# A change to a kernel

A Trainium2 kernel in Tile. Each change is traced through the code before it is run; then its result is given, and at the end why.

## The inputs

From the reference program:

~~~python
D_MODEL = 1024
BATCH = 1
SEQ = 512
DEPTH = 2
N_MIXERS = 2
N_A = (DEPTH + 1) // 2
N_B = DEPTH // 2
N_SUB = 3
D_FF = 2816
FFN_RES = 0.5
EPS = 1e-6
MLA_HEADS = 16
Q_LORA = 384
KV_LORA = 256
QK_NOPE = 64
QK_ROPE = 32
V_HEAD = 64
ROPE_THETA = 10000.0
Q_BLOCK = 128
DIL_GROUPS = ((128, 1), (512, 4), (2048, 16))
N_GROUPS = 3
DIL_HEADS = 16
DIL_HEAD_DIM = 64
DIL_BLOCK = 128
DIL_WIDTH = DIL_HEADS * DIL_HEAD_DIM
N_BUCKETS = 32
MAX_DISTANCE = 2048
kernel_name = "hybrid_mla_dilated_macaron"
_drawn_inputs = setup_inputs
def setup_inputs(seed: int = 0) -> dict:
    key = jax.random.key(seed)
    ks = jax.random.split(key, 20)
    D = D_MODEL
    nrm = lambda k, shape, fan: jax.random.normal(k, shape, jnp.float32) * fan ** -0.5
    return {
        "x": jax.random.normal(ks[0], (BATCH, SEQ, D), jnp.float32),
        "c": jax.random.normal(ks[1], (BATCH, D), jnp.float32),
        "norm_pre": 1.0 + 0.05 * jax.random.normal(ks[2], (DEPTH, N_SUB, D), jnp.float32),
        "norm_post": 1.0 + 0.05 * jax.random.normal(ks[3], (DEPTH, N_SUB, D), jnp.float32),
        "w_mod": nrm(ks[4], (DEPTH, D, N_SUB * 3 * D), D) * 0.5,
        "b_mod": 0.02 * jax.random.normal(ks[5], (DEPTH, N_SUB * 3 * D), jnp.float32),
        "ffn_w_gate": nrm(ks[6], (DEPTH, 2, D, D_FF), D),
        "ffn_w_up": nrm(ks[7], (DEPTH, 2, D, D_FF), D),
        "ffn_w_down": nrm(ks[8], (DEPTH, 2, D_FF, D), D_FF),
        "mla_w_in": nrm(ks[9], (N_A, D, Q_LORA + KV_LORA + QK_ROPE), D),
        "mla_q_norm": 1.0 + 0.05 * jax.random.normal(ks[10], (N_A, Q_LORA), jnp.float32),
        "mla_w_q_up": nrm(ks[11], (N_A, Q_LORA, MLA_HEADS * (QK_NOPE + QK_ROPE)), Q_LORA),
        "mla_kv_norm": 1.0 + 0.05 * jax.random.normal(ks[12], (N_A, KV_LORA), jnp.float32),
        "mla_w_kv_up": nrm(ks[13], (N_A, KV_LORA, MLA_HEADS * (QK_NOPE + V_HEAD)), KV_LORA),
        "mla_w_o": nrm(ks[14], (N_A, MLA_HEADS * V_HEAD, D), MLA_HEADS * V_HEAD),
        "dil_w_in": nrm(ks[15], (N_B, D, N_GROUPS * 3 * DIL_WIDTH), D),
        "dil_w_o": nrm(ks[16], (N_B, DIL_WIDTH, D), DIL_WIDTH),
        "rel_bias": 0.5 * jax.random.normal(ks[17], (N_BUCKETS, N_GROUPS * DIL_HEADS), jnp.float32),
    }
def setup_inputs(seed=0):
    import zlib
    import numpy as np
    out = dict(_drawn_inputs(seed))
    spreads = {}
    factors = {'mla_q_norm': 8.0, 'mla_kv_norm': 3.641}
    for name, (base, spread) in spreads.items():
        noise = np.random.default_rng([zlib.crc32(name.encode()), seed]).standard_normal(out[name].shape)
        drawn = base * np.exp(spread * noise) if base else spread * noise
        out[name] = __import__('jax').numpy.asarray(drawn.astype(out[name].dtype))
    for name, factor in factors.items():
        out[name] = (out[name] * factor).astype(out[name].dtype)
    return out
~~~

## The kernel

This version passes the check below. Parts that the changes do not touch are left out, as marked.

~~~python
from contextlib import ExitStack
import concourse.bass as bass
import concourse.tile as tile
from concourse import mybir
from concourse.masks import make_identity
F32 = mybir.dt.float32
F32R = mybir.dt.float32r
AF = mybir.ActivationFunctionType
ALU = mybir.AluOpType
PSUM = bass.MemoryType.PSUM
P = 128
SEQ = 512
D = 1024
# ... lines 14 to 36 stand in the diff
    def __init__(self, parts):
        self.parts = [x.rearrange("p (k c) -> p k c", c=P) for x in parts]
    def __getitem__(self, at):
        rows, k, cols = at
        return self.parts[k // 4][rows, k % 4, cols]
class Trunk:
    def __init__(self, ctx, tc, a):
        self.ctx, self.tc, self.nc, self.a = ctx, tc, tc.nc, a
        nc = tc.nc
        self.cp = ctx.enter_context(tc.tile_pool(name="const", bufs=1))
        self.ring = ctx.enter_context(tc.tile_pool(name="ring", bufs=SLOTS))
        self.sl = ctx.enter_context(tc.tile_pool(name="sl", bufs=SLICES))
# ... lines 49 to 57 stand in the diff
        small = self.cp.tile([P, 144 + 48 + 48 + 5], F32, name="small")
        nc.sync.dma_start(small, a["small"])
        self.bmod = small[:, 0:144].rearrange("p (l n k) -> p l n k", l=2, n=9)
        self.gpre = small[:, 144:192].rearrange("p (l n k) -> p l n k", l=2, n=3)
        self.gpost = small[:, 192:240].rearrange("p (l n k) -> p l n k", l=2, n=3)
        self.glat = small[:, 240:245]
        self.ident = self.cp.tile([P, P], F32, name="ident")
        make_identity(nc, self.ident)
        self.ones = self.cp.tile([P, 1], F32, name="ones")
        nc.vector.memset(self.ones, 1.0)
        self.mhalf = self.cp.tile([P, 4], F32, name="mhalf")
        nc.vector.memset(self.mhalf, -0.5)
        self.A = self.cp.tile([P, 2, 3, KT], F32, name="mA")
        self.S = self.cp.tile([P, 2, 3, KT], F32, name="mS")
        self.G = self.cp.tile([P, 2, 3, KT], F32, name="mG")
    def bank(self, tag="mm"):
        return self.ps.tile([P, SEQ], F32, tag=tag, name=tag)
    def s(self, dtype=F32):
        return self.sl.tile([P, SEQ], dtype, tag="s", name="s")
    def t(self, tag, bufs=2):
        return self.tmp.tile([P, SEQ], F32, tag=tag, name=tag, bufs=bufs)
    def load(self, src):
        n = src.shape[-1]
        raw = self.ring.tile([P, CH], F32, tag="raw", name="raw", bufs=RAW)[:, :n]
        self.nc.sync.dma_start(raw, src)
        return raw
    def weights(self, src, flat=False):
        raw = self.load(src)
        n = src.shape[-1]
        hi = self.ring.tile([P, CH], F32R, tag="whi", name="whi")[:, :n]
        lo = self.ring.tile([P, CH], F32R, tag="wlo", name="wlo")[:, :n]
        self.nc.scalar.activation(hi, raw, AF.Copy)
        for r in (slice(0, n // 2), slice(n // 2, n)):
            self.nc.vector.tensor_tensor(lo[:, r], raw[:, r], f(hi[:, r]), ALU.subtract)
        return [t if flat else t.rearrange("p (k c) -> p k c", c=P) for t in (hi, lo)]
    def weights_sliced(self, src):
        nc = self.nc
        raw = self.load(src)
        hi, lo = [self.s(F32R), self.s(F32R)], [self.s(F32R), self.s(F32R)]
        for j in range(2):
            r = raw[:, j * SEQ : (j + 1) * SEQ]
            nc.scalar.activation(hi[j], r, AF.Copy)
            nc.vector.tensor_tensor(lo[j], r, f(hi[j]), ALU.subtract)
        return [Halves(x) for x in (hi, lo)]
    def mm3(self, out, w, m, first, last):
        mm = self.nc.tensor.matmul
# ... lines 104 to 123 stand in the diff
        t = self.tmp.tile([P, 2], F32, tag="mt", name="mt", bufs=4)
        nc.vector.tensor_tensor_reduce(
            raw, raw, self.cs, 1.0, 0.0, ALU.mult, ALU.add, accum_out=t[:, 0:1]
        )
        self.mod_out(l, n, k, t, lambda out, b: nc.vector.tensor_tensor(out, t[:, 0:1], b, ALU.add))
    def mod_load(self, l, n, k):
        raw = [self.s(), self.s()]
        for j, r in enumerate(raw):
            self.nc.sync.dma_start(r, self.a["w_mod"][l, n, k][:, j * SEQ : (j + 1) * SEQ])
        return raw
    def mod_halves(self, l, n, k, raw):
        nc = self.nc
        t = self.tmp.tile([P, 2], F32, tag="mt", name="mt", bufs=4)
        for j, r in enumerate(raw):
            nc.vector.tensor_tensor_reduce(
# ... lines 139 to 143 left out
                ALU.mult,
                ALU.add,
                accum_out=t[:, j : j + 1],
            )
        self.mod_out(
# ... lines 149 to 152 left out
            lambda out, b: nc.vector.scalar_tensor_tensor(
                out, t[:, 0:1], t[:, 1:2], b, ALU.add, ALU.add
            ),
        )
    def mod_out(self, l, n, k, t, total):
        nc = self.nc
        sub, kind = divmod(n, 3)
        col = slice(k, k + 1)
        b = self.bmod[:, l, n, col]
        if kind == 0:
            total(self.S[:, l, sub, col], b)
            return
        total(t[:, 1:2], b)
        if kind == 1:
            nc.vector.scalar_tensor_tensor(
                self.A[:, l, sub, col], t[:, 1:2], 1.0, self.gpre[:, l, sub, col], ALU.add, ALU.mult
            )
        else:
            res = 1.0 if sub == 1 else 0.5
# ... lines 172 to 177 stand in the diff
                self.mod(*self.todo.pop(0))
# ... lines 179 to 184 stand in the diff
        st, first = st or self.bank("aux"), not st
        for i, s in enumerate(srcs):
            for j in range(n // P):
                self.nc.tensor.matmul(
                    st[:, j : j + 1],
                    s[:, j * P : (j + 1) * P],
                    self.ones,
                    start=first and i == 0 and j == 0,
                    stop=last and i == len(srcs) - 1,
                    skip_group_check=True,
                )
        return st
    def root(self, st, n, width):
        nc = self.nc
        nb = n // P
        with self.tc.high_priority(offset=2 * HOT):
            v = self.tmp.tile([P, 4], F32, tag="ms", name="ms")[:, :nb]
            nc.vector.tensor_scalar(v, st[:, :nb], 1.0 / width, EPS, ALU.mult, ALU.add)
            r = self.tmp.tile([P, 4], F32, tag="rs", name="rs")[:, :nb]
            nc.gpsimd.tensor_tensor(r, v, self.mhalf[:, :nb], ALU.pow)
        return r
    def spread(self, r, n):
        rb = self.bank("aux")
        for j in range(n // P):
            self.nc.tensor.matmul(
                rb[:, j * P : (j + 1) * P],
                r[:, j : j + 1].broadcast_to([P, P]),
                self.ident,
                start=True,
                stop=True,
            )
        return rb[:, :n]
    def sq(self, src, n):
        s = self.t("sq", SB)
        self.nc.scalar.activation(s[:, :n], src, AF.Square)
# ... lines 220 to 254 stand in the diff
            for m in mods:
                raws[m, k] = self.mod_load(*m, k)
# ... lines 257 to 276 stand in the diff
            banks[u] = [self.bank("mm" if 2 * u + g < 4 else "aux") for g in range(2)]
# ... lines 278 to 288 stand in the diff
            elif u:
                feed((u,), (0, 1))
        fold(2)
# ... lines 292 to 387 stand in the diff
    def gate_up_load(self, ft, sliced=False):
        t = self.t
        make = t.weights_sliced if sliced else t.weights
        self.w[ft] = [make(t.a["w_gu"][self.l, self.s, ft, g]) for g in range(2)]
    def gate_up_mm(self, ft, lo, hi, banks, ks):
# ... lines 393 to 395 left out
        for g in range(2):
            for k in ks:
                t.mm3(
# ... lines 399 to 402 left out
                    k == KT - 1,
                )
    def gate_up_out(self, ft, lo, hi, banks):
        t, nc = self.t, self.t.nc
        q = self.group(ft)
        j = ft - GROUPS[q][0]
        if q not in self.g:
            self.g[q] = [[], []]
        if j == len(self.g[q][0]):
            for x in self.g[q]:
                x.append(t.s(F32R))
# ... lines 414 to 418 left out
        nc.vector.tensor_tensor(v, s, banks[1], ALU.mult)
        nc.scalar.activation(ghi, v, AF.Copy)
        eng = nc.gpsimd if n < SEQ and ft < HEAD else nc.vector
        eng.tensor_tensor(glo, v, f(ghi), ALU.subtract)
    def head(self, ft, lo, hi):
# ... lines 424 to 462 stand in the diff
    def push(self, arg, *stages):
        self.live.append([arg, list(stages), 0])
        self.step()
    def step(self):
        for u in reversed(self.live):
            if u[2] == 0 or u[2] >= self.lag:
                u[1].pop(0)(u[0])
            u[2] += 1
        self.live = [u for u in self.live if u[1]]
    def flush(self):
        while self.live:
            self.step()
class Mixer:
# ... lines 476 to 507 stand in the diff
        nc.scalar.activation(hi, src, AF.Copy)
        nc.vector.tensor_tensor(lo, src, f(hi), ALU.subtract)
        self.o[0].append(hi)
        self.o[1].append(lo)
class Mla(Mixer):
    heads = 6
    w_o = "mla_o"
    def head(self, u, lo, hi):
        t, nc = self.t, self.t.nc
        n = hi - lo
        if lo == 0:
            if u == 0:
                self.w, self.lat, self.sq = {}, {}, {}
                self.latn = {}
                self.cos, self.sin, self.mask = [t.s() for _ in range(3)]
                for q, x in enumerate((self.cos, self.sin, self.mask)):
                    nc.sync.dma_start(x, t.a["mla_tab"][q])
            self.w[u] = t.weights(t.a["mla_in"][u])
            self.lat[u] = t.s()
        b = t.bank()[:, :n]
        for k in range(KT):
            t.mm3(
                b, [x[:, k, :] for x in self.w[u]], [x[k][:, lo:hi] for x in t.h], k == 0, k == KT - 1
            )
        lat = self.lat[u][:, lo:hi]
        if u == 2:
            t1, t2 = t.t("u", UB)[:, :n], t.t("u", UB)[:, :n]
            r, s = slice(64, 96), slice(96, 128)
            nc.vector.tensor_tensor(t1[r], b[r], self.cos[r, lo:hi], ALU.mult)
            nc.vector.tensor_tensor(t2[r], b[s], self.sin[s, lo:hi], ALU.mult)
            nc.vector.tensor_tensor(lat[r], t1[r], t2[r], ALU.add)
            return
        nc.scalar.activation(lat, b, AF.Copy)
        self.sq[u, lo] = t.sq(lat, n)
        for us, at in (((0, 1), 0), ((3, 4, 5), 2)):
            if u == us[-1]:
                self.norm(us, at, lo, hi)
    def norm(self, us, at, lo, hi):
        t, nc = self.t, self.t.nc
        n = hi - lo
        rb = t.rms([self.sq[u, lo] for u in us], n, P * len(us))
        for j, u in enumerate(us):
            if lo == 0:
                self.latn[u] = [t.s(F32R) for _ in range(2)]
            hh, hl = [x[:, lo:hi] for x in self.latn[u]]
# ... lines 553 to 593 left out
    def rope(self, g):
# ... lines 595 to 598 left out
        nc.vector.tensor_tensor(t1, b, self.cos, ALU.mult)
        nc.gpsimd.tensor_tensor(t2, t2, self.sin, ALU.mult)
        nc.vector.tensor_tensor(t1, t1, t2, ALU.add)
        for p in range(2):
            q = self.q[2 * g + p] = [t.s() for _ in range(2)]
            for e in range(2):
                r = t1[64 * p + 32 * e : 64 * p + 32 * e + 32]
                if p:
                    nc.gpsimd.tensor_scalar(q[e][64:96], r, 1.0, 0.0, ALU.mult, ALU.add)
                else:
                    nc.scalar.activation(q[e][64:96], r, AF.Copy)
    BESIDE = {
# ... lines 611 to 626 left out
        16: (("key", 2, 1),),
        17: (("query", 2, 1),),
        19: (("key", 3, 0),),
        20: (("rope", 3),),
# ... lines 631 to 639 stand in the diff
        sc = 96.0**-0.5
        if i == 0:
            self.st = t.tmp.tile([P, 4, 6], F32, tag="st", name="st", bufs=3), {}
        st, box = self.st
        q, k = self.q[c], self.k[c]
        def score(i):
            n = (i + 1) * P
            box[i] = []
            for e in range(2):
                s = t.bank()[:, :n]
                nc.tensor.matmul(s, q[e][0:96, i * P : n], k[e][0:96, :n], start=True, stop=True)
                p = (t.t("u", UB) if i % 2 else t.t("sq", SB))[:, :n]
                nm, z = st[:, i, e : e + 1], st[:, i, 2 + e : 3 + e]
                nc.vector.tensor_tensor_reduce(
                    p, s, self.mask[:, SEQ - n :], -sc, 3e38, ALU.add, ALU.min, accum_out=nm
                )
                nc.scalar.activation(p, p, AF.Exp, bias=nm, scale=-1.0, accum_out=z)
                box[i].append(p)
            r = st[:, i, 4:6]
            nc.vector.reciprocal(r, st[:, i, 2:4])
            p = box[i]
            nc.vector.tensor_scalar(p[0], p[0], r[:, 0:1], None, ALU.mult)
            nc.scalar.activation(p[1], p[1], AF.Copy, scale=r[:, 1:2])
        def turn(i):
            n = (i + 1) * P
            tag = "gg" if i % 2 else "silu"
            ps = [t.bank("aux")]
            ys = [t.t(tag)]
            if i < 2:
                ps.append(ps[0][:, n:])
                ys.append(ys[0][:, n:])
            else:
                ps.append(t.bank("aux"))
                ys.append(t.t(tag))
            for e in range(2):
                for j in range(i + 1):
                    r = slice(j * P, (j + 1) * P)
                    nc.tensor.transpose(ps[e][:, r], box[i][e][:, r], t.ident)
            if i < 2:
                nc.vector.tensor_copy(ys[0][:, : 2 * n], ps[0][:, : 2 * n])
            else:
                nc.scalar.activation(ys[0][:, :n], ps[0][:, :n], AF.Copy)
                nc.vector.tensor_copy(ys[1][:, :n], ps[1][:, :n])
            box[i] = ys
        def weigh(i):
            if i == 0:
                box["o"] = t.bank("aux")
# ... lines 687 to 694 left out
                        stop=i == j == 3,
                        skip_group_check=True,
                    )
            if i == 3:
# ... lines 699 to 704 stand in the diff
        self.rope(0)
        self.query(0, 0)
        self.value(0, 0)
        self.value(1, 0)
        for c in range(8):
            for i in range(4):
# ... lines 711 to 723 stand in the diff
    BLOCKS = (
        (0, ((0, 384, 128, 0), (1, 256, 256, 0))),
        (0, ((2, 128, 256, 0), (3, 0, 256, 0))),
        (1, tuple((j, j * P, P, 256) for j in range(4))),
        (2, tuple((j, j * P, P, 384) for j in range(4))),
    )
    def tables(self):
        t, nc = self.t, self.t.nc
        self.tv = t.dram.tile([3, 16, 384], F32, name="tv")
        hot = [t.s() for _ in range(3)]
# ... lines 734 to 736 left out
        for g in range(3):
            nc.sync.dma_start(hot[g][0:33, 0:384], t.a["dil_hot"][g])
            b = t.bank("aux")
# ... lines 740 to 745 left out
    def bias_of(self, h):
# ... lines 747 to 749 left out
        def put(dst, g, cols):
            v = self.tv[g, h]
            rows = dst.shape[0]
            src = bass.AP(tensor=v.tensor, offset=v.offset, ap=[[1, rows], [1, cols]])
            nc.sync.dma_start(dst, src)
# ... lines 755 to 767 left out
    def back(ap):
        step, n = ap.ap[-1]
# ... lines 770 to 786 left out
    def tile(self, p, u, lo, hi):
        t, nc = self.t, self.t.nc
        g, kind = divmod(u, 3)
        n = hi - lo
        if lo == 0:
            self.wt = getattr(self, "wt", {})
            self.wt[p, u] = t.weights(t.a["dil_in"][p, u])
            self.qkv[p, u] = t.s()
        w = self.wt[p, u]
        b = t.bank()[:, :n]
        for k in range(KT):
            t.mm3(b, [x[:, k, :] for x in w], [x[k][:, lo:hi] for x in t.h], k == 0, k == KT - 1)
        dst = self.qkv[p, u]
        runs = (SEQ, P, 32)[g]
        part = runs * n // SEQ
        at = runs * lo // SEQ
        if kind:
            at = runs - at - part
        for q in range(1 if g < 2 else 4):
            if g == 0:
                out, src = dst[:, at : at + part], b
            elif g == 1:
                out = dst.rearrange("p (r l) -> p r l", r=4)[:, :, at : at + part]
                src = self.order(b, 1)
            else:
                out = self.split(dst, 2)[:, q, :, at : at + part]
                src = self.order(b, 2)[:, q]
            if kind:
                src = self.back(src)
            nc.scalar.activation(out, src, AF.Copy)
        turn, self.later = self.later, None
        if turn:
            turn()
        if kind == 2:
            def turn():
                x = t.bank("aux")
                for j in range(4):
                    r = slice(j * P, (j + 1) * P)
                    nc.tensor.transpose(x[:, r], dst[:, r], t.ident)
                v = self.qkv[p, u] = t.s()
                nc.vector.tensor_copy(v, x)
            self.later = turn
    def scores(self, p, u):
        t, nc = self.t, self.t.nc
        if u == 0:
            self.pairs.pop(p - 2, None)
            self.pairs[p] = {
                "bias": [self.bias_of(2 * p + e) for e in range(2)],
                "m": t.tmp.tile([P, 3, 4, 2], F32, tag="dm", name="dm", bufs=2),
                "z": t.tmp.tile([P, 3, 4, 2], F32, tag="dz", name="dz", bufs=2),
                "y": {},
            }
        pair = self.pairs[p]
# ... lines 840 to 843 left out
        at = 0
        for i, k0, n, b0 in blocks:
            for e in range(2):
                rows = slice(64 * e, 64 * e + 64)
# ... lines 848 to 855 left out
        for e in range(2):
            pair["y"][u, e] = y[e]
            at = 0
            for i, k0, n, b0 in blocks:
                c = slice(at, at + n)
                nc.vector.tensor_tensor_reduce(
# ... lines 862 to 868 left out
                    accum_out=pair["m"][:, g, i, e : e + 1],
# ... lines 870 to 898 left out
    def exps(self, p):
        nc = self.t.nc
        pair = self.pairs[p]
        for u, (g, blocks) in enumerate(self.BLOCKS):
            for e in range(2):
                y = pair["y"][u, e]
                at = 0
                for i, k0, n, b0 in blocks:
                    c = y[:, at : at + n]
                    one = slice(e, e + 1)
                    nc.scalar.activation(
# ... lines 910 to 912 left out
                        bias=pair["top"][:, g, i, one],
                        scale=-1.0,
                        accum_out=pair["z"][:, g, i, one],
# ... lines 916 to 935 left out
    TURNS = (
# ... lines 937 to 941 left out
    def turn(self, p, step):
        t, nc = self.t, self.t.nc
        _, tag, pieces, _ = self.TURNS[step]
        y = self.pairs[p]["y"]
        out = self.pairs[p][step] = []
        for e in range(2):
            x = t.t(tag)
            if pieces is None:
                nc.vector.transpose(x, y[3, e])
            else:
                b = t.bank("aux")
                for c, (u, j) in enumerate(pieces):
                    nc.tensor.transpose(
                        b[:, c * P : (c + 1) * P], y[u, e][:, j * P : (j + 1) * P], t.ident
                    )
                n = len(pieces) * P
                nc.vector.tensor_copy(x[:, :n], b[:, :n])
            out.append(x)
    def weigh(self, p, step):
        t, nc = self.t, self.t.nc
        g, _, _, products = self.TURNS[step]
        pair = self.pairs[p]
        if step == 0:
            pair["acc"] = t.bank("aux")
        v = self.qkv[p, 3 * g + 2]
        for nth, (kt, c0, n, at) in enumerate(products):
            for e in range(2):
                rows = slice(64 * e, 64 * e + 64)
                out, rhs = pair["acc"][rows], pair[step][e][:, c0 : c0 + n]
                if g == 0:
                    out = out[:, at : at + n]
                elif g == 1:
                    out = self.order(out, 1)[:, at]
                else:
                    out = self.order(out, 2)[:, at]
                    rhs = rhs.rearrange("p (a l) -> p a l", a=4)
                nc.tensor.matmul(
# ... lines 979 to 981 left out
                    start=step == nth == 0,
                    stop=step == nth == 3,
                    skip_group_check=True,
                )
        if step == 3:
            x = t.s()
            nc.vector.tensor_tensor(x, pair["acc"], pair["r"], ALU.mult)
            self.of.append(x)
    def mix(self, p, step):
        if step < 4:
            self.turn(p, step)
        if step:
# ... lines 994 to 999 stand in the diff
            self.tile(0, u, 0, SEQ)
        for p in range(7):
            for n, u in enumerate(self.ORDER):
                if n < 4:
# ... lines 1004 to 1013 left out
        self.later()
        self.scores(7, 1)
        self.mix(6, 3)
        self.scores(7, 2)
        self.mix(6, 4)
        self.scores(7, 3)
# ... lines 1020 to 1033 stand in the diff
        subs = [{"ffn": Ffn, "mla": Mla, "dil": Dil}[kind](t, l, i) for kind, l, i in plan]
        first = subs[0]
        t.todo = [
            (s.l, 3 * s.i + n, k)
            for s in subs
            for n in ((2,) if s is first else range(3))
            for k in range(KT)
        ]
        t.start(first)
        for s, nxt in zip(subs, subs[1:] + [None]):
            s.rest()
            t.transition(s, nxt)
def bucket(dist):
    import numpy as np
    if dist < 16:
        return dist
    r = np.log(np.float32(dist) / np.float32(16)) / np.float32(np.log(2048 / 16)) * np.float32(16)
    return min(16 + int(np.int32(np.float32(r))), 31)
def layout(i):
    import numpy as np
# ... lines 1054 to 1060 stand in the diff
        np.concatenate(
            [cols(g[k]) for k in ("b_mod", "norm_pre", "norm_post", "mla_kv_norm", "mla_q_norm")],
            axis=1,
        )
    )
    out["c"] = c(g["c"])
    out["w_mod"] = c(g["w_mod"].transpose(0, 2, 1).reshape(2, 9, KT, P, D))
    gu = np.stack([g["ffn_w_gate"], g["ffn_w_up"]], axis=2)
# ... lines 1069 to 1077 stand in the diff
    w = np.concatenate([w[:, 384:640], kr, ks, kr, ks, w[:, :384]], axis=1)
    def tiles(w):
        k, n = w.shape[0] // P, w.shape[1] // P
        return c(w.reshape(k, P, n, P).transpose(2, 1, 0, 3)).reshape(n, P, k * P)
    out["mla_in"] = tiles(w)
    kv = g["mla_w_kv_up"][0].reshape(256, 16, 128)
    q = g["mla_w_q_up"][0].reshape(384, 16, 96)
    kn = tiles(kv[:, :, :64].reshape(256, 1024)).reshape(4, 2, P, 256)
    qn = tiles(q[:, :, :64].reshape(384, 1024)).reshape(4, 2, P, 384)
    qr = tiles(q[:, :, 64:].reshape(384, 512))
# ... lines 1088 to 1094 stand in the diff
    ang = ang.astype(np.float64)
    cos = np.tile(np.cos(ang), (8, 1))
    sin = np.tile(np.concatenate([-np.sin(ang), np.sin(ang)]), (4, 1))
    mask = np.zeros((P, SEQ))
    mask[:, SEQ - P :] = np.where(np.arange(P)[None, :] <= np.arange(P)[:, None], 0.0, -1e30)
# ... lines 1100 to 1106 stand in the diff
    for q, (dil, top, most) in enumerate(((1, 127, 128), (4, 127, 127), (16, 31, 31))):
        for rel in range(most + 1):
            hot[q, bucket(rel * dil), top + rel] = 8.0
            hot[q, 32, top + rel] = 0.0
# ... lines 1111 to 1113 left out
def kernel(**inputs):
    import numpy as np
    import concourse.bacc as bacc
    from concourse.bass_utils import run_bass_kernel_spmd
    arrays = layout(inputs)
    nc = bacc.Bacc("TRN2", target_bir_lowering=False, num_devices=1)
    a = {
# ... lines 1121 to 1129 stand in the diff
~~~

## The check

Each version is built for the chip and then run in the instruction-level simulator with its race detector on. The run must end, and the outputs must be finite and agree with the reference within bounds. A version can fail by a data race, a semaphore race, a deadlock, NaN or inf, wrong values, a read of memory that it has not written, or a refusal by the build. The simulator fills memory that was never written with NaN and refuses most reads of bytes that still belong to an earlier tile. Tile gives a tile its slot at its first write; tiles of one tag take their slots in the order in which the code first writes them, while other ready work may be reordered; a deadlock over slots is found when the kernel is built.

## Change 1, to the kernel above

~~~diff
--- before.py
+++ after.py
@@ -14,23 +14,24 @@
 KT = D // P
 D_FF = 2816
 FT = D_FF // P
-GROUPS = ((0, 8), (8, 7), (15, 7))
+GROUPS = ((0, 5), (5, 6), (11, 5), (16, 6))
 EPS = 1e-6
+PART = 3
 CH = 1024
 RAW = 5
 PUMP = 1
 SLICES = 44
 SLOTS = 6
-TAIL = 6
 KQ = 2
 UB = 4
 SB = 4
 HOT = 400
 HEAD = 3
-SUMS = (5, 2, 1)
-SPARE = (3, 5, 6, 7)
+SPARE = (1, 3, 5, 7)
+TURN = 26
 START = 4
 HT = SEQ // 2
+TT = SEQ // P
 def f(ap):
     return ap.bitcast(F32)
 class Halves:
@@ -49,9 +50,12 @@
         self.tmp = ctx.enter_context(tc.tile_pool(name="tmp", bufs=2))
         self.ps = ctx.enter_context(tc.tile_pool(name="ps", bufs=4, space=PSUM))
         self.dram = ctx.enter_context(tc.tile_pool(name="dr", bufs=1, space=bass.MemoryType.DRAM))
-        self.side, self.due = None, 0
+        self.due = []
         self.todo = []
-        self.x = self.cp.tile([P, KT, SEQ], F32, name="x")
+        self.rows = {}
+        self.x = self.cp.tile([P, TT, D], F32, name="x")
+        for i in range(TT):
+            nc.sync.dma_start(self.x[:, i], a["x"][i])
         self.cs = self.cp.tile([P, D], F32, name="cs")
         nc.sync.dma_start(self.cs, a["c"].broadcast_to([P, D]))
         nc.scalar.activation(self.cs, self.cs, AF.Silu)
@@ -104,20 +108,14 @@
         mm(out, w[0], m[0], start=first, stop=False)
         mm(out, w[0], m[1], start=False, stop=False)
         mm(out, w[1], m[0], start=False, stop=last)
-        self.turn_side()
-    def begin(self, steps):
-        self.side = steps
-        self.due = next(steps)
-    def turn_side(self):
-        self.due -= 1
-        if self.side and self.due <= 0:
-            self.due = next(self.side, 0)
-            if not self.due:
-                self.side = None
-    def finish(self):
-        for _ in self.side or ():
-            pass
-        self.side = None
+        self.count(out.shape[-1] // HT)
+    def after(self, n, step):
+        self.due.append([n, step])
+    def count(self, n):
+        for d in self.due:
+            d[0] -= n
+        while self.due and self.due[0][0] <= 0:
+            self.due.pop(0)[1]()
     def mod(self, l, n, k):
         nc = self.nc
         raw = self.load(self.a["w_mod"][l, n, k])
@@ -172,6 +170,9 @@
             nc.vector.scalar_tensor_tensor(
                 self.G[:, l, sub, col], t[:, 1:2], res, self.gpost[:, l, sub, col], ALU.mult, ALU.mult
             )
+            if k == KT - 1:
+                row = self.rows[l, sub] = self.dram.tile([D], F32, name=f"row{l}{sub}")
+                nc.sync.dma_start(row.rearrange("(k p) -> p k", p=P), self.G[:, l, sub])
     def pump(self, n=1):
         for _ in range(n):
             if self.todo:
@@ -179,6 +180,13 @@
     def settle(self, sub):
         while any((l, n // 3) == (sub.l, sub.i) for l, n, k in self.todo):
             self.pump()
+    def gates(self, sub):
+        while (sub.l, sub.i) not in self.rows:
+            self.pump()
+        self.gb = self.tmp.tile([P, D], F32, tag="gb", name="gb", bufs=1)
+        self.nc.sync.dma_start(
+            self.gb, self.rows[sub.l, sub.i].rearrange("(o n) -> o n", o=1).broadcast_to([P, D])
+        )
     def rms(self, srcs, n, width):
         return self.spread(self.root(self.sums(srcs, n), n, width), n)
     def sums(self, srcs, n, st=None, last=True):
@@ -220,35 +228,41 @@
         return s[:, :n]
     def new_h(self):
         self.h = [[self.s(F32R) for k in range(KT)] for p in range(2)]
-    def modulate(self, l, sub, k, lo, hi, rb, later=False, spare=False):
+    def scale(self, sub, k):
+        return [m[:, sub.l, sub.i, k : k + 1] for m in (self.A, self.S)]
+    def modulate(self, sub, k, lo, hi, src, spare=False):
         nc = self.nc
+        a, b = self.scale(sub, k)
         u = self.t("u", UB)[:, : hi - lo]
-        sh = self.S[:, l, sub, k : k + 1]
-        nc.vector.scalar_tensor_tensor(
-            u, self.x[:, k, lo:hi], self.A[:, l, sub, k : k + 1], rb, ALU.mult, ALU.mult
-        )
-        hh = self.h[0][k][:, lo:hi]
-        nc.scalar.activation(hh, u, AF.Identity, bias=sh)
+        hh, hl = [x[k][:, lo:hi] for x in self.h]
+        nc.scalar.activation(hh, src, AF.Identity, bias=b, scale=a)
         if spare:
-            nc.scalar.activation(u, u, AF.Identity, bias=sh)
-            nc.gpsimd.tensor_tensor(self.h[1][k][:, lo:hi], u, f(hh), ALU.subtract)
-            return None
-        def low():
-            nc.vector.scalar_tensor_tensor(
-                self.h[1][k][:, lo:hi], u, sh, f(hh), ALU.add, ALU.subtract
-            )
-        return low if later else low()
+            nc.scalar.activation(u, src, AF.Identity, bias=b, scale=a)
+            nc.gpsimd.tensor_tensor(hl, u, f(hh), ALU.subtract)
+        else:
+            nc.vector.tensor_scalar(u, src, a, b, ALU.mult, ALU.add)
+            nc.vector.tensor_tensor(hl, u, f(hh), ALU.subtract)
+    def square(self, src, junk, total):
+        self.nc.scalar.activation(junk, src, AF.Square, scale=D**-0.5, accum_out=total)
+    def scale_of(self, ss):
+        nc = self.nc
+        with self.tc.high_priority(offset=2 * HOT):
+            v = self.tmp.tile([P, 2], F32, tag="ms", name="ms", bufs=4)
+            nc.vector.scalar_tensor_tensor(v[:, 0:1], ss[:, 0:1], EPS, ss[:, 1:2], ALU.add, ALU.add)
+            nc.gpsimd.tensor_tensor(v[:, 1:2], v[:, 0:1], self.mhalf[:, 0:1], ALU.pow)
+        return v[:, 1:2]
+    def pair(self):
+        return self.tmp.tile([P, 2], F32, tag="ss", name="ss", bufs=6)
+    def normal(self, i, out):
+        nc = self.nc
+        ss = self.pair()
+        for d in range(2):
+            self.square(self.x[:, i, d * SEQ : (d + 1) * SEQ], out[d], ss[:, d : d + 1])
+        r = self.scale_of(ss)
+        for d in range(2):
+            nc.scalar.activation(out[d], self.x[:, i, d * SEQ : (d + 1) * SEQ], AF.Copy, scale=r)
     def start(self, sub):
         nc = self.nc
-        acc = None
-        for k in range(0, KT, 2):
-            nc.sync.dma_start(self.x[:, k : k + 2, :], self.a["x"][:, k : k + 2, :])
-            for q in (k, k + 1):
-                s = self.sq(self.x[:, q, :], SEQ)
-                if acc is None:
-                    acc = s
-                else:
-                    nc.vector.tensor_tensor(acc, acc, s, ALU.add)
         mods = [(sub.l, 3 * sub.i + n) for n in (0, 1)]
         raws = {}
         def fetch(k):
@@ -257,20 +271,31 @@
         def fold(k):
             for m in mods:
                 self.mod_halves(*m, k, raws.pop((m, k)))
-        def turn(k):
-            low.append(self.modulate(sub.l, sub.i, k, 0, SEQ, rb, True))
         def feed(us, ks):
             for u in us:
                 sub.gate_up_mm(u, 0, SEQ, banks[u], ks)
-        low = []
         self.first = sub
         fetch(0)
         fetch(1)
-        fold(0)
-        rb = self.s()
-        nc.scalar.activation(rb, self.rms([acc], SEQ, D), AF.Copy)
-        fold(1)
+        xt = [self.bank("mm" if k < 4 else "aux") for k in range(KT)]
+        for i in range(TT):
+            t = [self.s(), self.s()]
+            self.normal(i, t)
+            for k in range(KT):
+                nc.tensor.transpose(
+                    xt[k][:, i * P : (i + 1) * P], t[k // 4][:, k % 4 * P :][:, :P], self.ident
+                )
+            if i < 2:
+                fold(i)
         self.new_h()
+        for k in range(2):
+            self.modulate(sub, k, 0, SEQ, xt[k])
+        for k in range(2, KT):
+            src, xt[k] = xt[k], self.s()
+            if k % 2:
+                nc.vector.tensor_copy(xt[k], src)
+            else:
+                nc.scalar.activation(xt[k], src, AF.Copy)
         units = range(START)
         banks = {}
         for u in units:
@@ -278,11 +303,7 @@
         for u in units:
             if u == START - 1:
                 fetch(2)
-            if u < 2:
-                turn(u)
             sub.gate_up_load(u, u >= SLOTS // 2)
-            if u < 2:
-                low[u]()
             if u == 1:
                 feed((0, 1), (0,))
                 feed((0, 1), (1,))
@@ -292,96 +313,74 @@
         for k in range(2, KT):
             if k + 1 < KT:
                 fetch(k + 1)
-            turn(k)
-            low[k]()
+            self.modulate(sub, k, 0, SEQ, xt[k])
             if k + 1 < KT:
                 fold(k + 1)
             feed(units, (k,))
         for u in units:
             sub.gate_up_out(u, 0, SEQ, banks[u])
-    def post_step(self, l, sub, k, lo, hi, rb, eng):
+    def new_y(self):
+        self.y = [[self.s(), self.s()] for _ in range(TT)]
+    def y_part(self, i, d, b, first):
         nc = self.nc
-        yk = self.y[k][:, lo:hi]
-        nc.vector.scalar_tensor_tensor(
-            yk, yk, self.G[:, l, sub, k : k + 1], rb, ALU.mult, ALU.mult
-        )
-        eng.tensor_tensor(self.x[:, k, lo:hi], self.x[:, k, lo:hi], yk, ALU.add)
-    def y_done(self, k, lo, hi):
-        nc = self.nc
-        n = hi - lo
-        yk = self.y[k][:, lo:hi]
-        if k == 0:
-            self.yacc = self.t("acc")
-            nc.scalar.activation(self.yacc, yk, AF.Square)
-        elif k < KT - 1:
-            acc = self.yacc[:, lo:hi]
-            nc.gpsimd.tensor_tensor(acc, acc, self.sq(yk, n), ALU.add)
-        else:
-            self.ysq = [self.yacc[:, lo:hi], self.sq(yk, n)]
+        with self.tc.high_priority(offset=HOT):
+            y = self.y[i][d]
+            if first:
+                nc.scalar.activation(y, b, AF.Copy)
+            else:
+                nc.vector.tensor_tensor(y, b, y, ALU.add)
+    def y_done(self, i, d):
+        with self.tc.high_priority(offset=HOT):
+            if d == 0:
+                self.ss = self.pair()
+            self.square(self.y[i][d], self.t("sq", SB), self.ss[:, d : d + 1])
     def transition(self, sub, nxt):
-        tail = range(KT - TAIL, KT)
         for u in (sub, nxt):
             if u:
                 self.settle(u)
         if nxt:
             self.new_h()
-        for lo in (0, HT):
-            for k in tail:
-                sub.out_unit(k, lo, lo + HT)
-            self.finish()
-            self.begin(self.half(sub, nxt, lo, lo + HT))
+        for i in range(TT):
+            sub.tail(i)
+            self.tile_done(nxt, i)
+            if nxt:
+                self.after(TURN, lambda i=i: self.turn(nxt, i))
         if nxt:
             for lo in (0, HT):
                 for u in range(nxt.heads):
                     nxt.head(u, lo, lo + HT)
-                self.finish()
-        self.finish()
-    AHEAD = {"y": (2, 3), "y root": 5, "x": (14, 5, 4), "x root": 5}
-    def half(self, sub, nxt, lo, hi):
+        self.count(4 * TURN)
+    def tile_done(self, nxt, i):
         nc = self.nc
-        n = hi - lo
-        l, i = sub.l, sub.i
-        ysq = self.ysq
-        st = None
-        for q, ahead in enumerate(self.AHEAD["y"]):
-            yield ahead
-            st = self.sums(ysq[q : q + 1], n, st, q == 1)
-        r = self.root(st, n, D)
-        yield self.AHEAD["y root"]
-        rb = self.spread(r, n)
-        if not nxt:
+        r = self.scale_of(self.ss)
+        for d in range(2):
+            y, c = self.y[i][d], slice(d * SEQ, (d + 1) * SEQ)
+            nc.vector.scalar_tensor_tensor(y, y, r, self.gb[:, c], ALU.mult, ALU.mult)
+            nc.vector.tensor_tensor(self.x[:, i, c], self.x[:, i, c], y, ALU.add)
+            if not nxt:
+                nc.sync.dma_start(self.a["out"][i][:, c], self.x[:, i, c])
+        if nxt:
+            self.normal(i, self.y[i])
+    def turn(self, nxt, i):
+        at = i % 2
+        if at == 0:
+            self.xt = [self.bank("aux") for _ in range(4)]
+        for k in range(KT):
+            self.nc.tensor.transpose(
+                self.xt[k // 2][:, k % 2 * HT + at * P :][:, :P],
+                self.y[i][k // 4][:, k % 4 * P :][:, :P],
+                self.ident,
+            )
+        if at:
+            lo = (i - 1) * P
             for k in range(KT):
-                self.post_step(l, i, k, lo, hi, rb, nc.gpsimd if k in (0, 2, 4) else nc.vector)
-                nc.sync.dma_start(self.a["out"][:, k, lo:hi], self.x[:, k, lo:hi])
-            return
-        accs = []
-        k = 0
-        for m in SUMS:
-            acc = None
-            for _ in range(m):
-                self.post_step(l, i, k, lo, hi, rb, nc.vector)
-                s = self.t("sq", SB)[:, :n]
-                nc.scalar.activation(s, self.x[:, k, lo:hi], AF.Square)
-                if acc is None:
-                    acc = s
-                else:
-                    nc.gpsimd.tensor_tensor(acc, acc, s, ALU.add)
-                k += 1
-            accs.append(acc)
-        st = None
-        for q, (acc, ahead) in enumerate(zip(accs, self.AHEAD["x"])):
-            yield ahead
-            st = self.sums([acc], n, st, q == len(accs) - 1)
-        r = self.root(st, n, D)
-        yield self.AHEAD["x root"]
-        rb = self.spread(r, n)
-        for k in range(KT):
-            self.modulate(nxt.l, nxt.i, k, lo, hi, rb, spare=k in SPARE)
+                src = self.xt[k // 2][:, k % 2 * HT :][:, :HT]
+                self.modulate(nxt, k, lo, lo + HT, src, k in SPARE)
 class Ffn:
     heads = HEAD
     def __init__(self, t, l, i):
         self.t, self.l, self.i, self.s = t, l, i, 0 if i == 0 else 1
-        self.w = {}
+        self.w, self.wd = {}, {}
         self.g = {}
     def group(self, ft):
         return max(q for q, (at, n) in enumerate(GROUPS) if at <= ft)
@@ -424,39 +423,45 @@
         banks = [self.t.bank()[:, : hi - lo] for g in range(2)]
         self.gate_up_mm(ft, lo, hi, banks, range(KT))
         self.gate_up_out(ft, lo, hi, banks)
-    def down(self, q, k, lo, hi):
-        t, nc = self.t, self.t.nc
+    def down(self, q, i, d):
+        t = self.t
         at, m = GROUPS[q]
-        if (q, k) not in self.w:
-            self.w[q, k] = t.weights(t.a["w_down"][self.l, self.s, k][:, at * P : (at + m) * P])
-        w = self.w[q, k]
-        b = t.bank()[:, : hi - lo]
+        if q not in self.wd:
+            self.wd[q] = [
+                t.weights(t.a["w_down"][self.l, self.s, at + j], flat=True) for j in range(m)
+            ]
+            if q == 0:
+                t.new_y()
+        b = t.bank()
         for j in range(m):
-            t.mm3(b, [x[:, j, :] for x in w], [x[j][:, lo:hi] for x in self.g[q]], j == 0, j == m - 1)
-        if q == 0 and k == 0:
-            t.y = [t.s() for _ in range(KT)]
-        yk = t.y[k][:, lo:hi]
-        with t.tc.high_priority(offset=HOT):
-            if q == 0:
-                nc.scalar.activation(yk, b, AF.Copy)
-            else:
-                nc.vector.tensor_tensor(yk, b, yk, ALU.add)
-            if q == len(GROUPS) - 1:
-                t.y_done(k, lo, hi)
-    def out_unit(self, k, lo, hi):
-        self.down(len(GROUPS) - 1, k, lo, hi)
+            t.mm3(
+                b,
+                [x[j][:, i * P : (i + 1) * P] for x in self.g[q]],
+                [x[:, d * SEQ : (d + 1) * SEQ] for x in self.wd[q][j]],
+                j == 0,
+                j == m - 1,
+            )
+        t.y_part(i, d, b, q == 0)
+    def tail(self, i):
+        for d in range(2):
+            self.down(len(GROUPS) - 1, i, d)
+            self.t.y_done(i, d)
     def rest(self):
         t = self.t
+        last = len(GROUPS) - 1
         for q, (at, n) in enumerate(GROUPS):
+            if q == last - 1:
+                t.gates(self)
             for ft in range(max(at, START if t.first is self else HEAD), at + n):
                 self.head(ft, 0, SEQ)
                 t.pump(PUMP)
-            for k in range(KT if q < len(GROUPS) - 1 else KT - TAIL):
-                self.down(q, k, 0, SEQ)
-                if t.first is self:
-                    t.pump(2)
-                elif q < len(GROUPS) - 1:
-                    t.pump(1)
+            for i in range(TT if q < last else 0):
+                for d in range(2):
+                    self.down(q, i, d)
+                    if t.first is self:
+                        t.pump(2 - d)
+                    elif d or q == 0:
+                        t.pump(1)
 class Pipe:
     def __init__(self, lag):
         self.lag, self.live = lag, []
@@ -476,32 +481,40 @@
     def __init__(self, t, l, i):
         self.t, self.l, self.i = t, l, i
         self.wo = {}
-        self.out = {}
         self.o = [[], []]
-    def out_unit(self, k, lo, hi):
-        self.out_part(k, lo, hi, range(KT))
-    def out_part(self, k, lo, hi, js):
-        t, nc = self.t, self.t.nc
-        if k not in self.wo:
-            self.wo[k] = t.weights(t.a[self.w_o][k])
-        if 0 in js:
-            self.out[k] = t.bank()[:, : hi - lo]
-        b = self.out[k]
+    def products(self, b, i, d, js):
+        t = self.t
         for j in js:
+            if j not in self.wo:
+                self.wo[j] = t.weights(t.a[self.w_o][j], flat=True)
             t.mm3(
                 b,
-                [x[:, j, :] for x in self.wo[k]],
-                [x[j][:, lo:hi] for x in self.o],
-                j == 0,
-                j == KT - 1,
+                [x[j][:, i * P : (i + 1) * P] for x in self.o],
+                [x[:, d * SEQ : (d + 1) * SEQ] for x in self.wo[j]],
+                j in (0, PART),
+                j in (PART - 1, KT - 1),
             )
-        if KT - 1 not in js:
-            return
-        if k == 0:
-            t.y = [t.s() for _ in range(KT)]
-        with t.tc.high_priority(offset=HOT):
-            nc.scalar.activation(t.y[k][:, lo:hi], b, AF.Copy)
-            t.y_done(k, lo, hi)
+    def part(self, n):
+        i, d = divmod(n, 2)
+        if n == 0:
+            self.t.new_y()
+        b = self.t.bank()
+        self.products(b, i, d, range(PART))
+        self.t.y_part(i, d, b, True)
+    def tail(self, i):
+        t = self.t
+        b = [None, None]
+        for d in range(2):
+            b[d] = t.bank()
+            self.products(b[d], i, d, range(PART, KT - (i == 0)))
+            if i:
+                t.y_part(i, d, b[d], False)
+                t.y_done(i, d)
+        if i == 0:
+            for d in range(2):
+                self.products(b[d], i, d, (KT - 1,))
+                t.y_part(i, d, b[d], False)
+                t.y_done(i, d)
     def put_o(self, src):
         t, nc = self.t, self.t.nc
         hi, lo = t.s(F32R), t.s(F32R)
@@ -631,9 +644,9 @@
         21: (("query", 3, 0),),
         23: (("key", 3, 1),),
         24: (("query", 3, 1),),
-        28: (("out_part", 0, 0, SEQ, range(0, 3)),),
-        29: (("out_part", 0, 0, SEQ, range(3, 5)),),
-        30: (("out_part", 0, 0, SEQ, range(5, 6)),),
+        28: (("part", 0),),
+        29: (("part", 1),),
+        30: (("part", 2),),
     }
     def attend(self, c, i, pipe):
         t, nc = self.t, self.t.nc
@@ -699,6 +712,7 @@
                 self.put_o(box["o"])
         pipe.push(i, score, turn, weigh)
     def rest(self):
+        self.t.gates(self)
         self.wv, self.wqk, self.v, self.q, self.k = [], {}, {}, {}, {}
         pipe = Pipe(2)
         self.key(0, 0)
@@ -711,13 +725,11 @@
                 self.attend(c, i, pipe)
                 for name, *args in self.BESIDE.get(4 * c + i, ()):
                     getattr(self, name)(*args)
-        ks = range(KT - TAIL)
-        for k in ks:
+        for ns in ((3, 4, 5), (6, 7)):
             pipe.step()
-            self.out_part(k, 0, SEQ, range(0 if k else 6, KT - 1))
+            for n in ns:
+                self.part(n)
         pipe.flush()
-        for k in ks:
-            self.out_part(k, 0, SEQ, range(KT - 1, KT))
 class Dil(Mixer):
     heads = 6
     w_o = "dil_o"
@@ -994,6 +1006,7 @@
             self.weigh(p, step - 1)
     def rest(self):
         t = self.t
+        t.gates(self)
         self.of = []
         self.tables()
         for u in self.ORDER[6:]:
@@ -1020,14 +1033,13 @@
         for x in self.of:
             self.put_o(x)
         self.exps(7)
-        ks = range(KT - TAIL)
-        for k in ks:
-            self.out_part(k, 0, SEQ, range(KT - 1))
+        for n in range(6):
+            self.part(n)
         for step in range(5):
             self.mix(7, step)
+            if step in (1, 2):
+                self.part(5 + step)
         self.put_o(self.of[-1])
-        for k in ks:
-            self.out_part(k, 0, SEQ, range(KT - 1, KT))
 def build(tc, a, plan):
     with ExitStack() as ctx:
         t = Trunk(ctx, tc, a)
@@ -1054,7 +1066,7 @@
     c = np.ascontiguousarray
     g = {k: np.asarray(v) for k, v in i.items()}
     out = {}
-    out["x"] = c(g["x"][0].T.reshape(KT, P, SEQ).transpose(1, 0, 2))
+    out["x"] = c(g["x"][0].reshape(TT, P, D))
     def cols(v):
         return v.reshape(-1, P).T
     out["small"] = c(
@@ -1069,9 +1081,7 @@
     out["w_gu"] = c(gu.reshape(2, 2, 2, KT, P, FT, P).transpose(0, 1, 5, 2, 4, 3, 6)).reshape(
         2, 2, FT, 2, P, CH
     )
-    out["w_down"] = c(
-        g["ffn_w_down"].reshape(2, 2, FT, P, KT, P).transpose(0, 1, 4, 3, 2, 5)
-    ).reshape(2, 2, KT, P, D_FF)
+    out["w_down"] = c(g["ffn_w_down"].reshape(2, 2, FT, P, D))
     w = g["mla_w_in"][0]
     kr = w[:, 640:672]
     ks = np.concatenate([kr[:, 16:], kr[:, :16]], axis=1)
@@ -1088,7 +1098,7 @@
     out["mla_qk0"] = c(np.concatenate([kn[:, 0], kn[:, 1], qr], axis=2))
     out["mla_qk1"] = c(np.concatenate([qn[:, 0], qn[:, 1]], axis=2))
     out["mla_v"] = c(kv[:, :, 64:].reshape(2, P, 1024))
-    out["mla_o"] = tiles(g["mla_w_o"][0])
+    out["mla_o"] = c(g["mla_w_o"][0].reshape(KT, P, D))
     ang = np.arange(SEQ, dtype=np.float32)[None, :] * (
         np.float32(10000.0) ** (-np.arange(16, dtype=np.float32) / np.float32(16))
     )[:, None]
@@ -1100,7 +1110,7 @@
     out["mla_tab"] = np.stack([cos, sin, mask]).astype(np.float32)
     w = g["dil_w_in"][0].reshape(1024, 3, 3, 8, 128).transpose(0, 3, 1, 2, 4).reshape(1024, 9216)
     out["dil_in"] = tiles(w).reshape(8, 9, P, CH)
-    out["dil_o"] = tiles(g["dil_w_o"][0])
+    out["dil_o"] = c(g["dil_w_o"][0].reshape(KT, P, D))
     out["rel_bias"] = c(g["rel_bias"])
     hot = np.zeros((3, 33, 384), np.float32)
     hot[:, 32, :] = -1e30
@@ -1121,9 +1131,9 @@
         n: nc.dram_tensor(n, v.shape, mybir.dt.from_np(v.dtype), kind="ExternalInput").ap()
         for n, v in arrays.items()
     }
-    a["out"] = nc.dram_tensor("out", (P, KT, SEQ), F32, kind="ExternalOutput").ap()
+    a["out"] = nc.dram_tensor("out", (TT, P, D), F32, kind="ExternalOutput").ap()
     with tile.TileContext(nc) as tc:
         build(tc, a, PLAN)
     r = run_bass_kernel_spmd(nc, [arrays], core_ids=[0])
     o = np.asarray(r.results[0]["out"])
-    return np.ascontiguousarray(o.transpose(1, 0, 2).reshape(D, SEQ).T)[None]
+    return np.ascontiguousarray(o.reshape(1, SEQ, D))
~~~

### Trace

1. Hunks in order.
 - Constants: `GROUPS` has four groups; `PART`, `TURN = 26` and `TT = 4` are new.
 - Trunk init: `x` becomes `[P, TT, D]`, with tokens on partitions; four loads.
 - `mm3`: the generator is replaced by `due`/`count`.
 - `mod_out`: a DRAM row is written per G. `gates` reads it broadcast into `gb`.
 - `modulate`, `square`, `scale_of`, `normal`: token-major norm; tags `ss`, `ms`, `u`.
 - `start`: transposes into eight banks.
 - `transition`, `tile_done`, `turn`: four `aux` banks per pair of token tiles.
 - `Ffn.down`, `Mixer.products/part/tail`: activations become stationary and flat weights moving.
 - Schedules in all three `rest`s; host layouts and output.

2. Product orientation. `w = x[j][:, i*P:(i+1)*P]` is [128 features, 128 tokens] and `m` is [128, 512] of flat weights. The Trainium skill's TensorE page gives `lhsT.T @ rhs`, so `b` is [128 tokens, 512 columns], one fp32 bank. The three products of `mm3` still cover hi·hi, hi·lo, lo·hi. Host `w_down` reshaped to `(2, 2, FT, P, D)` has row tile `at + j`, matching `g[q][j]`; `mla_o` and `dil_o` row tile j matches `o[j]`. The output `(TT, P, D)` reshapes straight to tokens.

3. Accumulation flags. `part` covers j = 0,1,2: start at 0, stop at 2. `tail` covers 3..7: start at 3, stop at 7. For i = 0 both d groups run 3..6 and then 7; does the second start clear the first? `b[d] = t.bank()` gives them separate banks, so no. The halves meet in `y_part(..., True)` and then `tensor_tensor(y, b, y, ALU.add)`. All sixteen `y` halves-by-part are covered: Mla runs n = 0,1,2, then 3,4,5 and 6,7; Dil runs 0..5, then `5 + step` = 6 and 7.

4. Weight ring, six slots each of `whi` and `wlo`. FFN groups hold 5, 6, 5, 6 entries, so a group of six fits exactly. During `down`, `pump` takes only `raw`. Mixer: `wo[0..2]` is last read by part 7; then 3..7 need five. Next heads load after the tail in code: three FFN units times two is six, or six mixer weights. None has to be first written before an older holder's last read. At Mla step 28 three slots are needed; the listed last query is at 24, so earlier weights have had their readers.

5. `s` slots, 44. Mixer tail: o 16 + y 8 + new h 16 = 40; FFN `g` of the next unit follows as `o` ends. FFN into Mla: y 8 + h 16 + tables 3 + lat 6 + latn 10 = 43, with `g` finished after the tails. In `start`, two folds end eight slices before h: 16 + 6 copies + 8 sliced weights + 4 fetched = 34. These fit.

6. Norm arithmetic. `Square` with scale `D**-0.5` and `accum_out` yields sum(x²)/D over each half; `(ss0 + EPS) + ss1` then power −0.5. `r` is one value per token, legal as a per-partition scalar. `normal` writes squares into `out[d]` as junk and then overwrites them with `Copy, scale=r`; the source is `x`, so nothing is lost. `tile_done` updates `x` first and then calls `normal(i, self.y[i])`, so `y` is free to reuse. In `scale_of` and `modulate` GpSimd touches only `v`, `mhalf`, `u`, `hh`, `hl`, all SBUF.

7. Gate row. `row.rearrange("(k p) -> p k")` puts G[p, k] at k·128 + p, matching feature order. The DMA is issued at k = 7, after columns 0..6 in `todo` order. `gates` pumps until the key exists. Is the first sub's row present? `todo` begins with its n = 2 entries. `gb` has one buffer; its earlier readers are in the previous `transition`. The destination has a strided last dimension: the skill's DMA page says one descriptor per element, about 1024, far below 65,535 per engine. Slow, but ordered by DRAM tile dependencies.

8. Space. `acc` (two of 2 KiB) goes and `gb` (4 KiB) comes; `x` stays 16 KiB. Growth is only the small `ss` and `ms` tiles. `ms` is asked for with `bufs=4` in `scale_of` and with the default in `root`; the printed lines do not show how the builder treats this. Either count serves the short lifetimes.

9. PSUM in `start`. Eight banks (4 `mm`, 4 `aux`) hold `xt[0..7]`. Four transposes fill each with columns 0..511. Banks 0 and 1 are read by `modulate`, 2..7 copied to slices, all before the gate/up banks are first written. No cycle.

10. Turn timing, FFN into Mla. A tail is 2·6 products counted as 2 each, 24. `turn(0)` fires at the first product of tail 2, `turn(1)` at the first of tail 3. `turn(2)` has 2 left, and heads count 1 each, so it fires in head 0; `turn(3)` fires at count 26, the second product of head 3. Columns 0..255 of h are written before the heads with lo = 0. Mixer tails count 20, so `turn(1)` is in tail 3 too. Heads with lo = 0 count 48, so all turns precede lo = 256.

11. Do the four `aux` banks of `turn(2)` close a cycle? In Mla, head 1 ends at count 16 and calls `norm((0, 1), ...)`, whose `sums` and `spread` need `aux`, between `turn(2)` and `turn(3)`. All four slots are held until `turn(3)` modulates. `turn(3)` needs `y[3]`, already normalised, existing h tiles and `u` slots. Head 2 takes `t1` and `t2` from `u`; its `lat[2]` waits behind `latn`, which waits for `norm`. That leaves two of four `u` slots, enough for `modulate` to cycle. Heads 2 and 3 use `mm`, not `aux`. So `turn(3)` can go ahead and free the banks, other ready work being reorderable.

12. One condition on step 11: if `norm` first writes a `u` tile from `rb`, that tile precedes the `modulate` ones in tag order and a cycle would form. Those lines are left out; nothing printed shows it. Dil's rest starts from `self.ORDER[6:]` and its printed `tile` takes `aux` only for kind 2; FFN heads take none.

13. `turn` columns: `k % 2 * HT + at * P` gives 0, 128, 256, 384 in a bank, and the source slice of 256 holds two token tiles for one k. `lo = (i - 1) * P` is 0 and 256. Engine reads of the same bank by ScalarE and VectorE are of one tile, which Tile serialises.

14. No fault is proven. The riskiest access is the `aux` demand of `norm` inside an open pair of turns; it closes through `turn(3)` depending only on `y`, h and two free `u` slots, with the omitted `norm` lines as residual risk. The strided row DMA and the two `ms` buffer counts are lesser build risks. Forecast: a pass.

Verdict before the run: it passes the check (chance of passing: 66 in 100).

### Result

The version was refused by the build.

~~~text
AssertionError: In a pool, same tags must have the same bufs, align_bytes and offset, but bufs 2 != 4 or align_bytes 32 != 32 or offset None != None for ms
  line 557, in head: self.norm(us, at, lo, hi)
  line 561, in norm: rb = t.rms([self.sq[u, lo] for u in us], n, P * len(us))
  line 191, in rms: return self.spread(self.root(self.sums(srcs, n), n, width), n)
  line 209, in root: v = self.tmp.tile([P, 4], F32, tag="ms", name="ms")[:, :nb]
~~~

## Trying a fix

Step 8 found this fault. The message's bufs 2 is the pool default in `root`, reached through `norm` and `rms`; its 4 is `scale_of`'s `ms` tile. A repair that keeps the one tag needs one count for both. Raising `root` keeps the change's four; other printed tags agree.

~~~diff
--- before.py
+++ after.py
@@ -207,5 +207,5 @@
         nb = n // P
         with self.tc.high_priority(offset=2 * HOT):
-            v = self.tmp.tile([P, 4], F32, tag="ms", name="ms")[:, :nb]
+            v = self.tmp.tile([P, 4], F32, tag="ms", name="ms", bufs=4)[:, :nb]
             nc.vector.tensor_scalar(v, st[:, :nb], 1.0 / width, EPS, ALU.mult, ALU.add)
             r = self.tmp.tile([P, 4], F32, tag="rs", name="rs")[:, :nb]
~~~

Both requests for `ms` now name four buffers, so the pool accepts them; the cost is two more slots of a few words per partition. The main risk is a fault behind the refusal: `norm` in head 1 needs an `aux` bank while `turn(2)` holds all four until `turn(3)`. If the left-out part of `norm` first writes a `u` tile there, the slots close a cycle. A space refusal is also possible but less likely. Chance of passing: 66 in 100.

The patched version deadlocked.

~~~text
DeadlockException: Deadlock detected!
Tile aux_3266 (needed by I-3267, InstMatmult from kernel.py::196) is waiting for a slot of tag 'aux' (without tag= or offset=, a tile's tag is its name) of pool 'ps' (bufs=4); all of that tag's slots are held by aux_3197, aux_3198, aux_3199, aux_3200.
Tile whi_3728 (needed by I-3730, InstActivation from kernel.py::93) is waiting for a slot of tag 'whi' (without tag= or offset=, a tile's tag is its name) of pool 'ring' (bufs=6); all of that tag's slots are held by whi_3184, whi_3232, whi_3292, whi_3330, whi_3406, whi_3442.
Tile raw_4069 (needed by I-4070, InstDMACopy from kernel.py::86) is waiting for a slot of tag 'raw' (without tag= or offset=, a tile's tag is its name) of pool 'ring' (bufs=5); all of that tag's slots are held by raw_3726, raw_3770, raw_3789, raw_3796, raw_3962.
[cut]
~~~

### A second try, on top of the first

The first fault is gone: the `ms` counts agree, and a deadlock that the refusal hid now shows. `aux_3266`, wanted at line 196 in `sums`, is likely `norm((0, 1), ...)` at the end of Mla head 1. The four holders, `aux_3197` to `aux_3200`, fit `self.xt` of `turn(2)`, which fires in head 0. They are released only by the `modulate` calls of `turn(3)`, which `TURN = 26` puts in head 3. A left-out line of `norm` likely writes a `u` tile that precedes theirs, closing the cycle. The `whi` and `raw` waits look like followers; the message is cut. One repair is to place `turn(3)` before that `norm`. Heads 0 and 1 count 8 each, so 16 is the largest lag that does; one constant serves every transition and keeps the banks shared by pairs.

~~~diff
--- before.py
+++ after.py
@@ -29,5 +29,5 @@
 HEAD = 3
 SPARE = (1, 3, 5, 7)
-TURN = 26
+TURN = 16
 START = 4
 HT = SEQ // 2
~~~

Turns 0, 1 and 2 now fire inside tails 1, 2 and 3, which count at least 20 each, and `turn(3)` fires at the last product of head 1, before `norm` asks for `aux` or writes `u`. So nothing that frees the banks stands behind `norm`. Writing `h` one tail earlier keeps the counted `s` demand at 40 of 44 for a mixer. Left-out lines, another slot cycle later in the kernel, or values not yet checked remain the risk. Chance of passing: 76 in 100.

The patched version passed the check.

The run confirms that both patches together pass the check; the patched version was not run on a chip. The first try says that step 8 found the fault; that step saw the two counts but judged them harmless. The second cures the lock by moving the last turn ahead of the latent norm. It gives up ten counts of the lag before each turn. Firing both turns of a pair together would be another place. That `norm` writes a `u` tile is a guess at left-out lines, which no run tested alone.

## Why change 1 failed

The first rule comes from the message: within one pool, tiles of one tag must have the same bufs, align_bytes and offset, and an omitted bufs means the pool's default. Before the change, `root` was the printed site that used the tag.

The second rule is about slots. Tiles of one tag are first written in code order, so a request for a bank closes a cycle when no bank of the tag is free and the readers that would free one need slots that come only after that request. The old `half` took its `aux` banks through `sums` and `spread` and kept only one of them, `st`, open from one of its steps to the next. The change leaves a pair's banks open across heads, and a request for the same tag stands between them.

On a chip. The build refuses this version, so no program exists and nothing reaches a chip.

The trace in hindsight. Step 8 failed. It saw the two counts for `ms` and dropped the point with "Either count serves the short lifetimes". That assumed the builder tolerates two counts for one tag, and step 14 ranked the conflict as a lesser risk.

Step 11 failed too. It placed the `aux` request between `turn(2)` and `turn(3)` correctly, then concluded that `turn(3)` "can go ahead and free the banks". The first patched version deadlocked with four `aux` tiles held. Step 12 had named the condition under which a cycle forms. The runs fit it but do not show the left-out lines of `norm`. The counts in step 10 gave the placement that the second try needed, and the patched version passed once `turn(3)` stood before `norm`.

To carry over. When a new tile call reuses a tag in a pool, compare its `bufs` with every other call of that tag that still runs, counting an omitted `bufs` as the pool's default. When tiles stay held between two deferred steps, look for any request of their tag that the code places between those steps.
